# A change to a kernel

A Trainium2 kernel in raw Bass for eight cores. Each change is traced through the code before it is run; then its result is given, and at the end why.

## The inputs

From the reference program:

~~~python
D_MODEL = 1024
BATCH = 4
SEQ = 4096
DEPTH = 1
MEM_LEN = 256
EPS = 1e-6
CONV_WIDTH = CONV_HEADS = None
CONV_K = 3
CONV_GROUPS = 8
CONV_DIM = D_MODEL
GM_HEADS = 8
GM_HEAD_DIM = D_MODEL // GM_HEADS
GM_DIM = GM_HEADS * GM_HEAD_DIM
CHUNK = 128
MIX_DIM = CONV_DIM + GM_DIM
IN_DIM = 4 * CONV_DIM + 3 * GM_DIM
X_HEADS = 4
X_HEAD_DIM = D_MODEL // X_HEADS
kernel_name = "hybrid_shortconv_gmlp_memxattn_block"
def setup_inputs(seed: int = 0) -> dict:
    key = jax.random.key(seed)
    ks = jax.random.split(key, 20)
    f32 = jnp.float32
    L = DEPTH
    nrm = lambda k, shape, scale: jax.random.normal(k, shape, f32) * scale
    return {
        "x": nrm(ks[0], (BATCH, SEQ, D_MODEL), 1.0),
        "mem": nrm(ks[1], (BATCH, MEM_LEN, D_MODEL), 1.0),
        "norm_mix_g": 1.0 + nrm(ks[2], (L, D_MODEL), 0.02),
        "w_in": nrm(ks[3], (L, D_MODEL, IN_DIM), D_MODEL ** -0.5),
        "conv_w": nrm(ks[4], (L, CONV_K, CONV_DIM), CONV_K ** -0.5),
        "gm_ln_g": 1.0 + nrm(ks[5], (L, GM_DIM), 0.02),
        "gm_ln_b": nrm(ks[6], (L, GM_DIM), 0.02),
        "gm_ws": nrm(ks[7], (L, GM_HEADS, CHUNK, CHUNK), 0.5 * CHUNK ** -0.5),
        "gm_bs": 1.0 + nrm(ks[8], (L, GM_HEADS, CHUNK), 0.02),
        "w_out": nrm(ks[9], (L, MIX_DIM, D_MODEL), MIX_DIM ** -0.5),
        "norm_x_g": 1.0 + nrm(ks[10], (L, D_MODEL), 0.02),
        "norm_mem_g": 1.0 + nrm(ks[11], (L, D_MODEL), 0.02),
        "w_q": nrm(ks[12], (L, D_MODEL, D_MODEL), D_MODEL ** -0.5),
        "w_kv": nrm(ks[13], (L, D_MODEL, 2 * D_MODEL), D_MODEL ** -0.5),
        "w_xo": nrm(ks[14], (L, D_MODEL, D_MODEL), D_MODEL ** -0.5),
        "norm_final_g": 1.0 + nrm(ks[15], (D_MODEL,), 0.02),
    }
~~~

## The kernel

This version passes the check below. Parts that the changes do not touch are left out, as marked.

~~~python
import numpy as np
from contextlib import ExitStack
import concourse.bass as bass
import concourse.mybir as mybir
from concourse.bass_utils import run_bass_kernel_spmd
F32 = mybir.dt.float32
BF16 = mybir.dt.bfloat16
AF = mybir.ActivationFunctionType
ALU = mybir.AluOpType
EPS = 1e-6
NCORES = 8
TOK = 2048
NT = 16
D = 1024
NSLOT = 7
PF = 3
NXS = 12
NX1 = 4
NS2 = 3
REGB = 35200
W_EL = 8192
class Arena:
    def __init__(self, base_ap, nelem):
        self.base = base_ap
        self.n = nelem
        self.off = 0
    def alloc(self, free_shape, dtype):
        n = int(np.prod(free_shape))
        nb = n * (2 if dtype == F32 else 1)
        nb = (nb + 15) // 16 * 16
        assert self.off + nb <= self.n, ("arena overflow", self.off, nb, self.n)
# ... lines 32 to 43 left out
GROUPS = [(kind, 0, tg) for tg in range(4) for kind in ("gc", "xa", "za", "gb")]
# ... lines 45 to 49 left out
FOLD = [("M", k, hp) for k in range(8) for hp in range(2)] + [("O", c, cg) for c in range(8) for cg in range(2)]
def zb_groups(j):
    return [g for tg in range(4) for g in (("zb", j, tg), FOLD[4 * j + tg])]
def v_groups(i):
    return [("v", i, tt) for tt in range(4)]
def u_groups(i):
    return [("u", 4 * (i // 4) + hh, i % 4) for hh in range(4)]
# ... lines 57 to 62 left out
GNO = {g: n for n, g in enumerate(GROUPS)}
KNO = {}
# ... lines 65 to 67 left out
BLOCKS = [("gc", 0), ("xa", 0), ("za", 0), ("gb", 0)]
# ... lines 69 to 72 left out
BNO = {b: n for n, b in enumerate(BLOCKS)}
COL = {"gb": 0, "gc": 1024, "xa": 2048, "za": 3072, "u": 4096, "zb": 5120}
NORM = [0, 1, 2, 3, 16] + list(range(4, 16)) + [17, 18]
NPOS = {i: n + 1 for n, i in enumerate(NORM)}
ON_ACT = [i for i in NORM if i < 17 and i % 4 in (0, 3)]
ON_DVE = [i for i in NORM if i not in ON_ACT]
def build_program():
    nc = bass.Bass("TRN2", target_bir_lowering=False)
    def din(name, shape):
        return nc.dram_tensor(name, list(shape), F32, kind="ExternalInput").ap()
# ... lines 83 to 102 left out
    out_d = nc.dram_tensor("out", [TOK, D], F32, kind="ExternalOutput").ap()
# ... lines 104 to 108 left out
    with ExitStack() as es:
        def sb(name, shape, dt):
            return es.enter_context(nc.sbuf_tensor("sb_" + name, list(shape), dt))
        def sem(name):
            return es.enter_context(nc.semaphore("s_" + name))
# ... lines 114 to 127 left out
        psf = [es.enter_context(nc.psum_tensor("ps%d" % b, [128, 512], F32)) for b in range(8)]
# ... lines 129 to 132 left out
        wxo = wout[:, 8:16, :]
        wv = [wout[:, 4 * cg:4 * cg + 4, :].rearrange("p j n -> p (j n)").rearrange("p (k n) -> p k n", k=8)
              for cg in range(2)]
        vo = regB[:, 0:W_EL].rearrange("p (k n) -> p k n", k=8)
        ar = Arena(regB, REGB)
# ... lines 138 to 171 left out
        ar = Arena(regA, 16400)
        x1 = ar.alloc([NX1, 1024], F32)
        gfin = ar.alloc([1024], F32)
        x1b = ar.alloc([2, 1024], BF16)
        x1T = ar.alloc([2, 8, 128], BF16)
        sq2 = ar.alloc([1024], BF16)
        ar = Arena(regB, late_end + NSLOT * 1024)
        ar.off = late_end
        Pb = ar.alloc([2, 1024], BF16)
        PT = ar.alloc([2, 8, 128], BF16)
        ssa = ar.alloc([NS2], F32)
        ssb = ar.alloc([NS2], F32)
        tma = ar.alloc([NS2], F32)
        tmb = ar.alloc([NS2], F32)
        rsa = ar.alloc([NS2], F32)
        rsb = ar.alloc([NS2], F32)
        smx = ar.alloc([2, 4], F32)
        nmx = ar.alloc([2, 4], F32)
        den = ar.alloc([2, 4], F32)
        rden = ar.alloc([2, 4], F32)
        def xst(i):
            s = i % NXS if i < 16 else -(i - 15)
            return mixT[:, 4 + s, :].bitcast(F32)
        def tbank(i):
            return psT[4 + i % 4]
        def dst_of(i):
            if i < 16:
                return hT, 2 + i * 128, 0, 128
            if i == 16:
                return hT, 0, 126, 2
            return mT, (i - 17) * 128, 0, 128
        s_ident, s_gmixb, s_gmem, s_gx = sem("ident"), sem("gmixb"), sem("gmem"), sem("gx")
        s_convw, s_lng, s_lnb, s_bsb = sem("convw"), sem("lng"), sem("lnb"), sem("bsb")
        s_wsb, s_tril, s_gfin = sem("wsb"), sem("tril"), sem("gfin")
        s_x = {i: sem("x%d" % i) for i in NORM}
        s_wb = [sem("wb%d" % n) for n in range(NSLOT)]
        s_wkv = [sem("wkv%d" % n) for n in range(4)]
        s_wout = [sem("wout%d" % n) for n in range(4)]
        s_wqt, s_wxo = sem("wqt"), sem("wxo")
        s_wv = [sem("wv%d" % n) for n in range(2)]
        s_x1 = [sem("x1_%d" % n) for n in range(NX1)]
        s_st = [sem("st%d" % n) for n in range(NX1)]
        s_const = sem("const")
        s_sq, s_tms, s_rs, s_hn, s_T = sem("sq"), sem("tms"), sem("rs"), sem("hn"), sem("T")
        s_hTa, s_hTd = sem("hTa"), sem("hTd")
        s_mm = sem("mm")
        s_of = {k: sem("ev_" + k) for k in ("gc", "xa", "za", "gb", "zb", "v", "u", "k", "vt", "M", "O")}
        s_halo, s_gch, s_yh = sem("halo"), sem("gch"), sem("yh")
        s_cv, s_gbc, s_a = sem("cv"), sem("gbc"), sem("a")
        s_wsm, s_wsT, s_wct, s_wsum, s_rb = sem("wsm"), sem("wsT"), sem("wct"), sem("wsum"), sem("rb")
        s_st4, s_mv, s_t4, s_r4, s_p4, s_n4 = sem("st4"), sem("mv"), sem("t4"), sem("r4"), sem("p4"), sem("n4")
        s_ab, s_sp, s_spt, s_bu, s_b = sem("ab"), sem("sp"), sem("spt"), sem("bu"), sem("b")
        s_s1, s_xa1, s_sqa, s_tma, s_rsa = sem("s1"), sem("xa1"), sem("sqa"), sem("tma"), sem("rsa")
        s_xb, s_nT, s_tb, s_sc, s_mx, s_nb = sem("xb"), sem("nT"), sem("tb"), sem("sc"), sem("mx"), sem("nb")
        s_E, s_rd, s_P, s_PT, s_pt, s_xo = sem("E"), sem("rd"), sem("P"), sem("PT"), sem("pt"), sem("xo")
        s_xa2, s_sqb, s_tmb, s_rsb, s_fin = sem("xa2"), sem("sqb"), sem("tmb"), sem("rsb"), sem("fin")
        def back_of(i):
            return (s_hTa, ON_ACT.index(i) + 1) if i in ON_ACT else (s_hTd, ON_DVE.index(i) + 1)
        def n_act(upto):
            return len([i for i in ON_ACT if i in upto])
        def n_dve(upto):
            return len([i for i in ON_DVE if i in upto])
        def ringno(j, tg):
            return 4 * j + tg
        def head(m):
            return 4 * (m // 16) + m % 4, m // 4 % 4
        S1B, SCB, OUTB, XTB, PTB = (6, 7), (0, 1), (2, 3), 4, 5
        SPB = (3, 4, 5)
        def pe_transpose(e, i):
            e.wait_ge(s_hn, NPOS[i])
            before = [t for t in NORM[:NPOS[i] - 1] if t % 4 == i % 4]
            if before:
                gone, val = back_of(before[-1])
                e.wait_ge(gone, val)
            pT = tbank(i)
            for kc in range(8):
                ins = e.transpose(out=pT[:, kc * 128:(kc + 1) * 128], in_=hn[:, i % 4, kc * 128:(kc + 1) * 128],
                                  identity=ident[:])
            ins.then_inc(s_T, 1)
        def pe_bank(e, g):
            n = GNO[g]
            if n >= 3:
                was = GROUPS[n - 3]
                e.wait_ge(s_of[was[0]], KNO[was])
            return psf[n % 3]
        def pe_group(e, kind, j, tg):
            bi = BNO[kind, j]
            slot = bi % NSLOT
            if tg == 0:
                e.wait_ge(s_wb[slot], 16 * (bi // NSLOT + 1))
            ps = pe_bank(e, (kind, j, tg))
            for k in range(8):
                ins = e.matmul(out=ps[:, :], lhsT=wblk[:, slot, k, :], rhs=hT[:, k, 2 + tg * 512:2 + (tg + 1) * 512],
                               start=(k == 0), stop=(k == 7))
            ins.then_inc(s_mm, 1)
        def pe_halo(e, j):
            if j > 0:
                e.wait_ge(s_gch, j)
            for kind, off in (("gc", 0), ("xa", 2)):
                slot = BNO[kind, j] % NSLOT
                for k in range(8):
                    ins = e.matmul(out=psf[3][:, off:off + 2], lhsT=wblk[:, slot, k, :], rhs=hT[:, k, 0:2],
                                   start=(k == 0), stop=(k == 7))
            ins.then_inc(s_halo, 1)
        def pe_kv(e):
            e.wait_ge(s_hTd, len(ON_DVE))
            for n in range(16):
                kind, c = ("k", n) if n < 8 else ("vt", n - 8)
                if n % 4 == 0:
                    e.wait_ge(s_wkv[n // 4], 16)
                ps = pe_bank(e, (kind, c, 0))
                for k in range(8):
                    ins = e.matmul(out=ps[:, 0:256], lhsT=wkv[:, k, n * 128:(n + 1) * 128], rhs=mT[:, k, :],
                                   start=(k == 0), stop=(k == 7))
                ins.then_inc(s_mm, 1)
        def pe_fold(e, g):
            kind, a, b = g
            ps = pe_bank(e, g)
            if kind == "M":
# ... lines 291 to 293 left out
                for hh in range(2):
                    h = 2 * b + hh
                    for kk in range(2):
                        ins = e.matmul(out=ps[:, hh * 256:(hh + 1) * 256], lhsT=wqt[:, 2 * h + kk, a * 128:(a + 1) * 128],
                                       rhs=kT[:, 2 * h + kk, :], start=(kk == 0), stop=(kk == 1))
            else:
                if (a, b) == (0, 0):
                    e.wait_ge(s_wxo, 16)
                    e.wait_ge(s_of["vt"], 8)
                h, mt = divmod(a, 2)
                for kk in range(2):
                    ins = e.matmul(out=ps[:, :], lhsT=vT[:, 2 * h + kk, mt * 128:(mt + 1) * 128],
                                   rhs=wxo[:, 2 * h + kk, b * 512:(b + 1) * 512], start=(kk == 0), stop=(kk == 1))
            ins.then_inc(s_mm, 1)
        def pe_v(e, i):
            cg, tg = divmod(i, 4)
            if tg == 0:
                e.wait_ge(s_wv[cg], 16)
            for tt in range(4):
                ps = pe_bank(e, ("v", i, tt))
                lo = 2 + (4 * tg + tt) * 128
                for k in range(8):
                    ins = e.matmul(out=ps[:, :], lhsT=hT[:, k, lo:lo + 128], rhs=wv[cg][:, k, :],
                                   start=(k == 0), stop=(k == 7))
                ins.then_inc(s_mm, 1)
        def pe_sp(e, m):
            i, hh = divmod(m, 4)
            j, tg = head(m)
            e.wait_ge(s_ab, 16 * i + 12 + hh + 1)
            if m == 0:
                e.wait_ge(s_rb, 8)
            if m >= 3:
                e.wait_ge(s_spt, m - 2)
            for ck in range(4):
                ins = e.matmul(out=psf[SPB[m % 3]][:, ck * 128:(ck + 1) * 128],
                               lhsT=gv[i % 2][:, ck, hh * 128:(hh + 1) * 128], rhs=WcT[:, j, :], start=True, stop=True)
            ins.then_inc(s_sp, 1)
        def pe_s1(e, t, cg):
            if t >= 1:
                e.wait_ge(s_xa1, 2 * (t - 1) + cg + 1)
            if t % 4 == 0 and cg == 0:
                e.wait_ge(s_b, 4 * (4 + t // 4) + 4)
            for n, jc in enumerate((8, 9, 10, 11, 12, 13, 14, 15, 0, 1, 2, 3, 4, 5, 6, 7)):
                if t == 0 and cg == 0 and jc % 4 == 0:
                    e.wait_ge(s_wout[jc // 4], 16)
                ins = e.matmul(out=psf[S1B[cg]][:, :], lhsT=mixT[:, jc, t * 128:(t + 1) * 128],
                               rhs=wout[:, jc, cg * 512:(cg + 1) * 512], start=(n == 0), stop=(n == 15))
            ins.then_inc(s_s1, 1)
        def pe_xT(e, t):
            e.wait_ge(s_xb, t + 1)
            if t == 0:
                e.wait_ge(s_spt, 32)
            else:
                e.wait_ge(s_tb, t)
            for kc in range(8):
                ins = e.transpose(out=psT[4][:, kc * 128:(kc + 1) * 128], in_=x1b[:, t % 2, kc * 128:(kc + 1) * 128],
                                  identity=ident[:])
            ins.then_inc(s_nT, 1)
        def pe_scores(e, t, b):
            if b == 0:
                e.wait_ge(s_tb, t + 1)
            if t == 0:
                e.wait_ge(s_of["u"], 32)
                e.wait_ge(s_of["v"], 32)
            else:
                e.wait_ge(s_E, 4 * (t - 1) + 2 * b + 2)
            for k in range(8):
                ins = e.matmul(out=psf[SCB[b]][:, :], lhsT=x1T[:, t % 2, k, :], rhs=km[:, k, b * 512:(b + 1) * 512],
                               start=(k == 0), stop=(k == 7))
            ins.then_inc(s_sc, 1)
        def pe_PT(e, t):
            e.wait_ge(s_P, 4 * t + 4)
            if t > 0:
                e.wait_ge(s_pt, t)
            for c in range(8):
                ins = e.transpose(out=psT[5][:, c * 128:(c + 1) * 128], in_=Pb[:, t % 2, c * 128:(c + 1) * 128],
                                  identity=ident[:])
            ins.then_inc(s_PT, 1)
        def pe_out(e, t, cg):
            if cg == 0:
                e.wait_ge(s_pt, t + 1)
            if t >= 1:
                e.wait_ge(s_xa2, 2 * (t - 1) + cg + 1)
            for c in range(8):
                ins = e.matmul(out=psf[OUTB[cg]][:, :], lhsT=PT[:, t % 2, c, :], rhs=vo[:, c, cg * 512:(cg + 1) * 512],
                               start=(c == 0), stop=(c == 7))
            ins.then_inc(s_xo, 1)
        def pe_attention(e):
            pe_s1(e, 1, 0)
            pe_xT(e, 0)
            pe_s1(e, 1, 1)
            pe_scores(e, 0, 0)
            pe_scores(e, 0, 1)
            for n in range(2, NT - 1):
                pe_s1(e, n, 0)
                pe_PT(e, n - 2)
                pe_xT(e, n - 1)
                pe_s1(e, n, 1)
                pe_scores(e, n - 1, 0)
                pe_scores(e, n - 1, 1)
                if n < NT - 2:
                    pe_out(e, n - 2, 0)
                    pe_out(e, n - 2, 1)
            pe_s1(e, 15, 0)
            pe_xT(e, 14)
            pe_s1(e, 15, 1)
            pe_scores(e, 14, 0)
            pe_scores(e, 14, 1)
            pe_out(e, 12, 0)
            pe_xT(e, 15)
            pe_PT(e, 13)
            pe_out(e, 12, 1)
            pe_scores(e, 15, 0)
            pe_PT(e, 14)
            pe_scores(e, 15, 1)
            pe_out(e, 13, 0)
            pe_out(e, 13, 1)
            pe_PT(e, 15)
            pe_out(e, 14, 0)
            pe_out(e, 14, 1)
            pe_out(e, 15, 0)
            pe_out(e, 15, 1)
        def pe_prog(e):
            e.wait_ge(s_ident, 16)
            for i in (0, 1, 2, 3, 16):
                pe_transpose(e, i)
            for tg in range(4):
                done = NORM[:NORM.index(4 * tg + 3) + 1]
                e.wait_ge(s_hTa, n_act(done))
                e.wait_ge(s_hTd, n_dve(done))
                pe_group(e, "gc", 0, tg)
                pe_group(e, "xa", 0, tg)
                if tg < 3:
                    pe_transpose(e, 4 * tg + 4)
                    pe_transpose(e, 4 * tg + 5)
                pe_group(e, "za", 0, tg)
                if tg == 0:
                    e.wait_ge(s_hTa, n_act(NORM[:5]))
                    pe_halo(e, 0)
                if tg < 3:
                    pe_transpose(e, 4 * tg + 6)
                    pe_transpose(e, 4 * tg + 7)
                pe_group(e, "gb", 0, tg)
            pe_transpose(e, 17)
            pe_transpose(e, 18)
            for j in range(1, 8):
                if j == 3:
                    pe_kv(e)
                for tg in range(4):
                    pe_group(e, "gc", j, tg)
                    pe_group(e, "xa", j, tg)
                    if tg == 0:
                        pe_halo(e, j)
                if j == 4:
# ... lines 448 to 486 left out
        def act_square(e, i):
            n = NPOS[i]
            e.wait_ge(s_x[i], 16)
            if n >= 3:
                e.wait_ge(s_sq, n - 1)
            e.activation(out=sqj[:, n % 2, :], in_=xst(i), func=AF.Square,
                         accum_out=ss[:, n - 1:n]).then_inc(s_sq, 1)
        def act_back(e, i):
            dst, lo, src, n = dst_of(i)
            e.wait_ge(s_T, NPOS[i])
            pv = tbank(i).rearrange("p (k t) -> p k t", k=8)
            e.activation(out=dst[:, :, lo:lo + n], in_=pv[:, :, src:src + n], func=AF.Copy).then_inc(s_hTa, 1)
        def act_evict(e, g, out, func, width=512):
            n = GNO[g]
            e.wait_ge(s_mm, n + 1)
            e.activation(out=out, in_=psf[n % 3][:, 0:width], func=func).then_inc(s_of[g[0]], 1)
        def act_gc(e, j, tg):
            s = ringno(j, tg)
            if s >= 2:
                e.wait_ge(s_of["xa"], s - 1)
            act_evict(e, ("gc", j, tg), gcs[:, tg % 2, :], AF.Copy)
        def act_halo(e, j):
            e.wait_ge(s_halo, j + 1)
            if j > 0:
                e.wait_ge(s_yh, j)
            e.activation(out=gch[:, 0:4], in_=psf[3][:, 0:4], func=AF.Copy).then_inc(s_gch, 1)
        def act_gb(e, j, tg):
            s = ringno(j, tg)
            if s >= 2:
                e.wait_ge(s_gbc, s - 1)
            act_evict(e, ("gb", j, tg), gbs[:, tg % 2, :], AF.Copy)
        def act_v(e, i, tt):
            if i >= 2 and tt == 0:
                e.wait_ge(s_sp, 4 * (i - 2) + 4)
            act_evict(e, ("v", i, tt), gv[i % 2][:, tt, :], AF.Gelu_apprx_tanh)
        def act_u(e, m):
            if m >= 2:
                e.wait_ge(s_bu, m - 1)
            act_evict(e, ("u",) + head(m), gub[:, m % 2, :], AF.Gelu_apprx_tanh)
        def act_norm(e, i, lo, hi):
            for q in range(lo, hi):
                tt, hh = divmod(q, 4)
                if q == lo or q == 8:
                    e.wait_ge(s_n4, 2 * i + q // 8 + 1)
                piece = gv[i % 2][:, tt, hh * 128:(hh + 1) * 128]
                e.activation(out=piece, in_=piece, func=AF.Identity, scale=rs4[:, i % 2, q:q + 1],
                             bias=nmr[:, i % 2, q:q + 1]).then_inc(s_ab, 1)
        def act_sqa(e, t):
            e.wait_ge(s_xa1, 2 * t + 2)
            if t == 15:
                e.wait_ge(s_sqa, t)
            elif t >= 3:
                e.wait_ge(s_sqb, t - 2)
            elif t > 0:
                e.wait_ge(s_sqa, t)
            e.activation(out=sq2, in_=x1[:, t % NX1, :], func=AF.Square,
                         accum_out=ssa[:, t % NS2:t % NS2 + 1]).then_inc(s_sqa, 1)
        def act_sqb(e, t):
            e.wait_ge(s_xa2, 2 * t + 2)
            e.wait_ge(s_sqa, t + 3 if t < 12 else NT)
            if t > 12:
                e.wait_ge(s_sqb, t)
            e.activation(out=sq2, in_=x1[:, t % NX1, :], func=AF.Square,
                         accum_out=ssb[:, t % NS2:t % NS2 + 1]).then_inc(s_sqb, 1)
        def act_exp(e, t):
            for h in range(4):
                if h % 2 == 0:
                    e.wait_ge(s_nb, 2 * t + h // 2 + 1)
                if t >= 2 and h == 0:
                    e.wait_ge(s_PT, t - 1)
                e.activation(out=Pb[:, t % 2, h * 256:(h + 1) * 256],
                             in_=psf[SCB[h // 2]][:, (h % 2) * 256:(h % 2 + 1) * 256], func=AF.Exp,
                             scale=rsa[:, t % NS2:t % NS2 + 1], bias=nmx[:, t % 2, h:h + 1],
                             accum_out=den[:, t % 2, h:h + 1]).then_inc(s_E, 1)
        def act_PT(e, t):
            e.wait_ge(s_PT, t + 1)
            if t >= 2:
                e.wait_ge(s_xo, 2 * (t - 1))
            e.activation(out=PT[:, t % 2, :, :].rearrange("p c t -> p (c t)"), in_=psT[5][:, :],
                         func=AF.Copy).then_inc(s_pt, 1)
        def act_attention(e):
            for n in range(NT - 1):
                if n >= 3:
                    act_sqb(e, n - 3)
                if n >= 2:
                    act_PT(e, n - 2)
                act_sqa(e, n)
                if n >= 1:
                    act_exp(e, n - 1)
            act_sqa(e, 15)
            act_exp(e, 14)
            act_PT(e, 13)
            act_sqb(e, 12)
            act_PT(e, 14)
            act_exp(e, 15)
            act_PT(e, 15)
            act_sqb(e, 13)
            act_sqb(e, 14)
            act_sqb(e, 15)
        def act_prog(e):
            for i in (1, 3, 5, 7, 9, 11):
                e.dma_start(out=xst(i), in_=x_d[i * 128:(i + 1) * 128, :]).then_inc(s_x[i], 16)
            e.wait_ge(s_const, 1)
            e.activation(out=sqj[:, 1, 0:1], in_=mhalf[:, 0:1], func=AF.Square).then_inc(s_sq, 1)
            e.wait_ge(s_sq, 1)
        def act_main(e):
            for i in (0, 1, 2, 3, 16):
                act_square(e, i)
            act_back(e, 0)
            act_back(e, 3)
            act_back(e, 16)
            for i in range(4, 8):
                act_square(e, i)
            for tg in range(4):
                if tg == 1:
                    for i in range(12, 16):
                        act_square(e, i)
                act_gc(e, 0, tg)
                if tg < 3:
                    act_back(e, 4 * tg + 4)
                act_evict(e, ("za", 0, tg), mixT[:, 0, tg * 512:(tg + 1) * 512], AF.Silu)
                if tg == 0:
                    act_halo(e, 0)
                if tg < 3:
                    act_back(e, 4 * tg + 7)
                act_gb(e, 0, tg)
                if tg == 0:
                    for i in range(8, 12):
                        act_square(e, i)
                if tg == 2:
                    act_square(e, 17)
                    act_square(e, 18)
            e.wait_ge(s_hn, len(NORM))
            e.wait_ge(s_sq, len(NORM) + 1)
            for j in range(1, 8):
# ... lines 622 to 664 left out
        def dve_hn(e, i):
# ... lines 666 to 672 left out
            if i < 17:
                ins = e.scalar_tensor_tensor(out=hn[:, i % 4, :], in0=xst(i), scalar=rs[:, n - 1:n], in1=gmixb,
                                             op0=ALU.mult, op1=ALU.mult)
            else:
                ins = e.tensor_scalar(out=hn[:, i % 4, :], in0=xst(i), scalar1=rs[:, n - 1:n], scalar2=None, op0=ALU.mult)
            ins.then_inc(s_hn, 1)
        def dve_back(e, i):
            dst, lo, src, n = dst_of(i)
            e.wait_ge(s_T, NPOS[i])
            pv = tbank(i).rearrange("p (k t) -> p k t", k=8)
            if i < 17:
                ins = e.tensor_copy(out=dst[:, :, lo:lo + n], in_=pv[:, :, src:src + n])
            else:
                ins = e.tensor_tensor(out=dst[:, :, lo:lo + n], in0=pv[:, :, src:src + n],
                                      in1=gmem[:, :].unsqueeze(2).broadcast_to([128, 8, n]), op=ALU.mult)
            ins.then_inc(s_hTd, 1)
        def dve_y(e, j, tg):
            n = GNO["xa", j, tg]
            s = ringno(j, tg)
            e.wait_ge(s_of["gc"], s + 1)
            e.wait_ge(s_mm, n + 1)
            if j >= 2 and tg == 0:
                e.wait_ge(s_cv, 12 * (j - 1))
            e.tensor_tensor(out=ybuf[:, j % 2, 2 + tg * 512:2 + (tg + 1) * 512], in0=psf[n % 3][:, :],
                            in1=gcs[:, tg % 2, :], op=ALU.mult).then_inc(s_of["xa"], 1)
        def dve_yh(e, j):
            e.wait_ge(s_gch, j + 1)
            e.tensor_tensor(out=ybuf[:, j % 2, 0:2], in0=gch[:, 0:2], in1=gch[:, 2:4], op=ALU.mult).then_inc(s_yh, 1)
# ... lines 701 to 722 left out
        def dve_fold(e, g):
# ... lines 724 to 727 left out
            if g == ("O", 0, 0):
                e.wait_ge(s_a, 32)
            e.wait_ge(s_mm, n + 1)
            if kind == "M":
                ins = e.tensor_scalar(out=km[:, a, b * 512:(b + 1) * 512], in0=psf[n % 3][:, :], scalar1=gx[:, a:a + 1],
                                      scalar2=None, op0=ALU.mult)
            else:
                ins = e.tensor_copy(out=vo[:, a, b * 512:(b + 1) * 512], in_=psf[n % 3][:, :])
            ins.then_inc(s_of[kind], 1)
        def dve_sp(e, m):
            j, tg = head(m)
            mix = mixT[:, 8 + j, tg * 512:(tg + 1) * 512]
            e.wait_ge(s_sp, m + 1)
            if m >= 2:
                e.wait_ge(s_b, m - 1)
            e.scalar_tensor_tensor(out=spt[:, m % 2, :].rearrange("p (c t) -> p c t", c=4),
                                   in0=psf[SPB[m % 3]][:, :].rearrange("p (c t) -> p c t", c=4), scalar=lng[:, j:j + 1],
                                   in1=Rb[:, j, :].unsqueeze(1).broadcast_to([128, 4, 128]),
                                   op0=ALU.mult, op1=ALU.add).then_inc(s_spt, 1)
            e.wait_ge(s_spt, m + 1)
            e.wait_ge(s_bu, m + 1)
            e.tensor_tensor(out=mix, in0=mix, in1=spt[:, m % 2, :], op=ALU.mult).then_inc(s_b, 1)
        def dve_stats(e, i, tt):
            par = i % 2
            e.wait_ge(s_of["v"], 4 * i + tt + 1)
            if i >= 2 and tt == 0:
                e.wait_ge(s_mv, 16 * (i - 1))
                e.wait_ge(s_n4, 2 * (i - 1))
            for hh in range(4):
                e.bn_stats(out=stt[:, par, 4 * tt + hh, :],
                           in_=gv[par][:, tt, hh * 128:(hh + 1) * 128]).then_inc(s_st4, 1)
            e.wait_ge(s_st4, 16 * i + 4 * tt + 4)
            for hh in range(4):
                e.bn_aggr(out=mvv[:, par, 4 * tt + hh, :], in_=stt[:, par, 4 * tt + hh, :]).then_inc(s_mv, 1)
        def dve_add1(e, t, cg):
            if cg == 0:
                e.wait_ge(s_x1[t % NX1], 16 * (t // NX1 + 1))
            e.wait_ge(s_s1, 2 * t + cg + 1)
            e.tensor_tensor(out=x1[:, t % NX1, cg * 512:(cg + 1) * 512], in0=psf[S1B[cg]][:, :],
                            in1=x1[:, t % NX1, cg * 512:(cg + 1) * 512], op=ALU.add).then_inc(s_xa1, 1)
        def dve_cast(e, t):
            e.wait_ge(s_xa1, 2 * t + 2)
            if t >= 2:
                e.wait_ge(s_nT, t - 1)
            e.tensor_copy(out=x1b[:, t % 2, :], in_=x1[:, t % NX1, :]).then_inc(s_xb, 1)
        def dve_xT(e, t):
            e.wait_ge(s_nT, t + 1)
            if t >= 2:
                e.wait_ge(s_sc, 2 * (t - 1))
            e.tensor_copy(out=x1T[:, t % 2, :, :].rearrange("p k t -> p (k t)"), in_=psT[4][:, :]).then_inc(s_tb, 1)
        def dve_max(e, t, b):
            e.wait_ge(s_sc, 2 * t + b + 1)
            e.tensor_reduce(out=smx[:, t % 2, 2 * b:2 * b + 2],
                            in_=psf[SCB[b]][:, :].rearrange("p (h m) -> p h m", h=2), op=ALU.max,
                            axis=mybir.AxisListType.X).then_inc(s_mx, 1)
            e.wait_ge(s_mx, 2 * t + b + 1)
            if b == 0:
                e.wait_ge(s_rsa, t + 1)
            e.tensor_scalar(out=nmx[:, t % 2, 2 * b:2 * b + 2], in0=smx[:, t % 2, 2 * b:2 * b + 2],
                            scalar1=rsa[:, t % NS2:t % NS2 + 1], scalar2=-1.0, op0=ALU.mult,
                            op1=ALU.mult).then_inc(s_nb, 1)
        def dve_share(e, t):
            for b in range(2):
                e.wait_ge(s_E, 4 * t + 2 * b + 2)
                e.reciprocal(out=rden[:, t % 2, 2 * b:2 * b + 2], in_=den[:, t % 2, 2 * b:2 * b + 2]).then_inc(s_rd, 1)
                e.wait_ge(s_rd, 2 * t + b + 1)
                for h in (2 * b, 2 * b + 1):
                    e.tensor_scalar(out=Pb[:, t % 2, h * 256:(h + 1) * 256], in0=Pb[:, t % 2, h * 256:(h + 1) * 256],
                                    scalar1=rden[:, t % 2, h:h + 1], scalar2=None, op0=ALU.mult).then_inc(s_P, 1)
        def dve_add2(e, t, cg):
            e.wait_ge(s_xo, 2 * t + cg + 1)
            e.tensor_tensor(out=x1[:, t % NX1, cg * 512:(cg + 1) * 512], in0=psf[OUTB[cg]][:, :],
                            in1=x1[:, t % NX1, cg * 512:(cg + 1) * 512], op=ALU.add).then_inc(s_xa2, 1)
        def dve_fin(e, t):
            if t == 0:
                e.wait_ge(s_gfin, 16)
            e.wait_ge(s_rsb, t + 1)
            e.scalar_tensor_tensor(out=x1[:, t % NX1, :], in0=x1[:, t % NX1, :], scalar=rsb[:, t % NS2:t % NS2 + 1],
                                   in1=gfin, op0=ALU.mult, op1=ALU.mult).then_inc(s_fin, 1)
        def dve_attention(e):
            for n in range(NT - 1):
                dve_add1(e, n, 0)
                if n >= 1:
                    dve_xT(e, n - 1)
                if n >= 3:
                    dve_fin(e, n - 3)
                dve_add1(e, n, 1)
                dve_cast(e, n)
                if n >= 1:
                    dve_max(e, n - 1, 0)
                    dve_max(e, n - 1, 1)
                if 2 <= n < NT - 2:
                    dve_add2(e, n - 2, 0)
                    dve_add2(e, n - 2, 1)
                if n >= 1:
                    dve_share(e, n - 1)
            dve_add1(e, 15, 0)
            dve_xT(e, 14)
            dve_add1(e, 15, 1)
            dve_cast(e, 15)
            dve_max(e, 14, 0)
            dve_max(e, 14, 1)
            dve_add2(e, 12, 0)
            dve_xT(e, 15)
            dve_share(e, 14)
            dve_add2(e, 12, 1)
            dve_max(e, 15, 0)
            dve_max(e, 15, 1)
            dve_share(e, 15)
            dve_add2(e, 13, 0)
            dve_add2(e, 13, 1)
            dve_fin(e, 12)
            dve_add2(e, 14, 0)
            dve_add2(e, 14, 1)
            dve_fin(e, 13)
            dve_add2(e, 15, 0)
            dve_add2(e, 15, 1)
            dve_fin(e, 14)
            dve_fin(e, 15)
        def dve_prog(e):
            for i in (0, 1, 2, 3):
                dve_hn(e, i)
            dve_back(e, 1)
            dve_back(e, 2)
            dve_hn(e, 16)
            for i in range(4, 8):
                dve_hn(e, i)
            for tg in range(4):
                dve_y(e, 0, tg)
                if tg == 0:
                    dve_yh(e, 0)
                if tg < 3:
                    dve_back(e, 4 * tg + 5)
                    dve_back(e, 4 * tg + 6)
                if tg == 1:
                    for i in range(12, 16):
                        dve_hn(e, i)
                dve_conv(e, 0, tg)
                if tg == 0:
                    for i in range(8, 12):
                        dve_hn(e, i)
# ... lines 869 to 911 left out
        def pool_rs(e, i):
            n = NPOS[i]
            e.wait_ge(s_sq, n + 1)
            e.tensor_scalar(out=tms[:, n - 1:n], in0=ss[:, n - 1:n], scalar1=1.0 / D, scalar2=EPS, op0=ALU.mult,
                            op1=ALU.add).then_inc(s_tms, 1)
            e.wait_ge(s_tms, n)
            e.tensor_tensor(out=rs[:, n - 1:n], in0=tms[:, n - 1:n], in1=mhalf[:, 0:1], op=ALU.pow).then_inc(s_rs, 1)
        def pool_blocks(e, lo, hi):
            for bi in range(lo, min(hi, len(BLOCKS))):
                slot = bi % NSLOT
                if bi >= NSLOT:
                    kind, j = BLOCKS[bi - NSLOT]
                    last = GNO[kind, j, 3] + 1
                    if kind == "xa" and j == 0:
                        e.wait_ge(s_halo, 1)
                    e.wait_ge(s_mm, last)
# ... lines 928 to 931 left out
        def pool_mix(e, j, tg):
            s = ringno(j, tg)
            mix = mixT[:, j, tg * 512:(tg + 1) * 512]
            e.wait_ge(s_gbc, s + 1)
            e.wait_ge(s_of["za"], s + 1)
            e.tensor_tensor(out=mix, in0=mix, in1=gbc[:, tg % 2, :], op=ALU.mult).then_inc(s_a, 1)
# ... lines 938 to 954 left out
        def pool_u(e, m):
            j, tg = head(m)
            mix = mixT[:, 8 + j, tg * 512:(tg + 1) * 512]
            e.wait_ge(s_of["u"], m + 1)
            e.tensor_tensor(out=mix, in0=mix, in1=gub[:, m % 2, :], op=ALU.mult).then_inc(s_bu, 1)
        def pool_wout(e, g):
            e.dma_start(out=wout[:, 4 * g:4 * g + 4, :], in_=w_out_v[:, 4 * g:4 * g + 4, :]).then_inc(s_wout[g], 16)
        def pool_rsa(e, t):
            sl = t % NS2
            e.wait_ge(s_sqa, t + 1)
            if t >= 3:
                e.wait_ge(s_E, 4 * (t - 2))
            e.tensor_scalar(out=tma[:, sl:sl + 1], in0=ssa[:, sl:sl + 1], scalar1=256.0 / D, scalar2=256.0 * EPS,
                            op0=ALU.mult, op1=ALU.add).then_inc(s_tma, 1)
            e.wait_ge(s_tma, t + 1)
            e.tensor_tensor(out=rsa[:, sl:sl + 1], in0=tma[:, sl:sl + 1], in1=mhalf[:, 0:1],
                            op=ALU.pow).then_inc(s_rsa, 1)
        def pool_rsb(e, t):
            sl = t % NS2
            e.wait_ge(s_sqb, t + 1)
            if t >= 3:
                e.wait_ge(s_fin, t - 2)
            e.tensor_scalar(out=tmb[:, sl:sl + 1], in0=ssb[:, sl:sl + 1], scalar1=1.0 / D, scalar2=EPS, op0=ALU.mult,
                            op1=ALU.add).then_inc(s_tmb, 1)
            e.wait_ge(s_tmb, t + 1)
            e.tensor_tensor(out=rsb[:, sl:sl + 1], in0=tmb[:, sl:sl + 1], in1=mhalf[:, 0:1],
                            op=ALU.pow).then_inc(s_rsb, 1)
        def pool_prog(e):
# ... lines 983 to 1004 left out
            for j in range(1, 8):
                for half in range(2):
# ... lines 1007 to 1009 left out
                    if gi <= 4:
                        cg = gi - 1
                        e.dma_start(out=wkv[:, :, cg * 512:(cg + 1) * 512],
                                    in_=w_kv_v[:, :, cg * 512:(cg + 1) * 512]).then_inc(s_wkv[cg], 16)
                    if gi == 2:
                        e.dma_start(out=wsb.rearrange("p h s -> p (h s)"), in_=ws_d).then_inc(s_wsb, 16)
# ... lines 1016 to 1025 left out
            for j in range(8):
                pool_blocks(e, loaded, bi + 1 + PF)
                loaded = max(loaded, min(bi + 1 + PF, len(BLOCKS)))
                if j == 4:
                    e.wait_ge(s_mm, GNO["M", 7, 1] + 1)
                    for cg in range(2):
                        e.dma_start(out=wv[cg], in_=w_v_v[:, :, cg * 512:(cg + 1) * 512]).then_inc(s_wv[cg], 16)
                bi += 1
            pool_stats(e, 0, 0)
# ... lines 1035 to 1037 left out
            pool_wout(e, 2)
            pool_wout(e, 3)
            pool_stats(e, 1, 0)
            pool_stats(e, 1, 1)
            for i in range(8):
                for hh in range(4):
                    pool_u(e, 4 * i + hh)
                if i == 2:
                    e.wait_ge(s_mm, GNO["v", 3, 3] + 1)
                    pool_wout(e, 0)
                if i == 3:
                    pool_blocks(e, len(BLOCKS) - 1, len(BLOCKS))
                if i < 6:
                    pool_stats(e, i + 2, 0)
                    pool_stats(e, i + 2, 1)
                if i == 5:
                    e.wait_ge(s_mm, GNO["v", 7, 3] + 1)
                    pool_wout(e, 1)
            for n in range(NT - 1):
                if n >= 3:
                    pool_rsb(e, n - 3)
                pool_rsa(e, n)
            pool_rsa(e, 15)
            for t in range(12, NT):
                pool_rsb(e, t)
        def sp_x(e, i):
            if i < 16:
                if i >= NXS:
                    e.wait_ge(s_hn, NPOS[i - NXS])
                e.dma_start(out=xst(i), in_=x_d[i * 128:(i + 1) * 128, :]).then_inc(s_x[i], 16)
            elif i == 16:
                e.dma_start(out=xst(i), in_=xh_d).then_inc(s_x[i], 16)
            else:
                e.dma_start(out=xst(i), in_=mem_d[(i - 17) * 128:(i - 16) * 128, :]).then_inc(s_x[i], 16)
        def sp_x1(e, t):
            xl = t % NX1
            if t >= NX1:
                e.wait_ge(s_st[xl], 16 * (t // NX1))
            e.dma_start(out=x1[:, xl, :], in_=x_d[t * 128:(t + 1) * 128, :]).then_inc(s_x1[xl], 16)
        def sp_store(e, t):
            xl = t % NX1
            e.wait_ge(s_fin, t + 1)
            e.dma_start(out=out_d[t * 128:(t + 1) * 128, :], in_=x1[:, xl, :]).then_inc(s_st[xl], 16)
        def sp_prog(e):
            sp_x(e, 0)
            e.dma_start(out=gmixb, in_=gmixb_d).then_inc(s_gmixb, 16)
            for i in (2, 16, 4, 6):
                sp_x(e, i)
            e.dma_start(out=gmem[:], in_=gmem_d).then_inc(s_gmem, 16)
            e.dma_start(out=gx[:], in_=gx_d).then_inc(s_gx, 16)
            e.dma_start(out=convw[:], in_=convw_d).then_inc(s_convw, 16)
            e.dma_start(out=lng[:], in_=lng_d).then_inc(s_lng, 16)
            e.dma_start(out=lnb[:], in_=lnb_d).then_inc(s_lnb, 16)
            e.dma_start(out=Rb.rearrange("p h s -> p (h s)"), in_=bsb_d).then_inc(s_bsb, 16)
            for i in (8, 10, 12, 13, 14, 15, 17, 18):
                sp_x(e, i)
            e.wait_ge(s_mm, len(GROUPS))
            for t in range(2):
                sp_x1(e, t)
            e.dma_start(out=gfin, in_=gfin_d).then_inc(s_gfin, 16)
            for t in range(2, NX1):
                sp_x1(e, t)
            for t in range(NT):
                sp_store(e, t)
                if t + NX1 < NT:
                    sp_x1(e, t + NX1)
            for xl in range(NX1):
                e.wait_ge(s_st[xl], 16 * (NT // NX1))
        with nc.Block() as block:
            @block.tensor
            def _(e):
                pe_prog(e)
            @block.scalar
            def _(e):
                act_prog(e)
                act_main(e)
            @block.vector
            def _(e):
                dve_prog(e)
            @block.gpsimd
            def _(e):
                pool_prog(e)
            @block.sync
            def _(e):
                sp_prog(e)
    return nc
_CACHE = {}
def _prep_inputs(inp):
    f = lambda a: np.ascontiguousarray(np.asarray(a, dtype=np.float32))
    x = f(inp["x"])
    mem = f(inp["mem"])
    vec8 = lambda v: f(np.asarray(v, dtype=np.float32).reshape(8, 128).T)
    common = {
        "w_in": f(np.concatenate([np.asarray(inp["w_in"][0], dtype=np.float32)[:, :5120],
                                  np.asarray(inp["w_in"][0], dtype=np.float32)[:, 6144:]], axis=1)
                  .reshape(8, 128, 48, 128).transpose(2, 1, 0, 3).reshape(48 * 128, D)),
        "w_v": f(np.asarray(inp["w_in"][0], dtype=np.float32)[:, 5120:6144]),
        "w_out": f(inp["w_out"][0]),
        "w_qt": f(np.asarray(inp["w_q"][0], dtype=np.float32).T),
        "w_kv": f(inp["w_kv"][0]),
        "w_xo": f(inp["w_xo"][0]),
        "gx": vec8(inp["norm_x_g"][0]),
        "gmem": vec8(inp["norm_mem_g"][0]),
        "gfin": f(np.broadcast_to(np.asarray(inp["norm_final_g"], dtype=np.float32)[None, :], (128, D))),
        "gmixb": f(np.broadcast_to(np.asarray(inp["norm_mix_g"][0], dtype=np.float32)[None, :], (128, D))),
        "convw": f(np.asarray(inp["conv_w"][0], dtype=np.float32).reshape(3, 8, 128).transpose(2, 1, 0).reshape(128, 24)),
        "lng": vec8(inp["gm_ln_g"][0]),
        "lnb": vec8(inp["gm_ln_b"][0]),
        "ws": f(np.asarray(inp["gm_ws"][0], dtype=np.float32).transpose(1, 0, 2).reshape(128, 1024)),
# ... lines 1147 to 1163 left out
def kernel(**inputs):
    in_maps = _prep_inputs(inputs)
    if "nc" not in _CACHE:
        _CACHE["nc"] = build_program()
    nc = _CACHE["nc"]
    res = run_bass_kernel_spmd(nc, in_maps, core_ids=list(range(NCORES)))
    out = np.empty((4, 4096, D), dtype=np.float32)
    for c in range(NCORES):
        b, half = divmod(c, 2)
        out[b, half * TOK:(half + 1) * TOK] = np.asarray(res.results[c]["out"], dtype=np.float32)
    return out
~~~

## The check

Each version is built for the chip and then run in the instruction-level simulator with its race detector on. The run must end, and the outputs must be finite and agree with the reference within bounds. A version can fail by a data race, a semaphore race, a deadlock, NaN or inf, wrong values, a read of memory that it has not written, or a refusal by the build. The simulator fills memory that was never written with NaN and refuses most reads of bytes that still belong to an earlier tile.

## Change 1, to the kernel above

~~~diff
--- before.py
+++ after.py
@@ -224,6 +224,7 @@
         s_s1, s_xa1, s_sqa, s_tma, s_rsa = sem("s1"), sem("xa1"), sem("sqa"), sem("tma"), sem("rsa")
         s_xb, s_nT, s_tb, s_sc, s_mx, s_nb = sem("xb"), sem("nT"), sem("tb"), sem("sc"), sem("mx"), sem("nb")
         s_E, s_rd, s_P, s_PT, s_pt, s_xo = sem("E"), sem("rd"), sem("P"), sem("PT"), sem("pt"), sem("xo")
+        s_dx, s_dp = sem("dx"), sem("dp")
         s_xa2, s_sqb, s_tmb, s_rsb, s_fin = sem("xa2"), sem("sqb"), sem("tmb"), sem("rsb"), sem("fin")
         def back_of(i):
             return (s_hTa, ON_ACT.index(i) + 1) if i in ON_ACT else (s_hTd, ON_DVE.index(i) + 1)
@@ -341,17 +342,16 @@
             ins.then_inc(s_s1, 1)
         def pe_xT(e, t):
             e.wait_ge(s_xb, t + 1)
-            if t == 0:
-                e.wait_ge(s_spt, 32)
-            else:
-                e.wait_ge(s_tb, t)
+            e.wait_ge(s_spt, 32)
             for kc in range(8):
                 ins = e.transpose(out=psT[4][:, kc * 128:(kc + 1) * 128], in_=x1b[:, t % 2, kc * 128:(kc + 1) * 128],
                                   identity=ident[:])
             ins.then_inc(s_nT, 1)
         def pe_scores(e, t, b):
-            if b == 0:
-                e.wait_ge(s_tb, t + 1)
+            if b == 0 and t < 15:
+                e.wait_ge(s_dx, 16 * (t + 1))
+            if b == 0 and t == 15:
+                e.wait_ge(s_tb, 1)
             if t == 0:
                 e.wait_ge(s_of["u"], 32)
                 e.wait_ge(s_of["v"], 32)
@@ -363,15 +363,17 @@
             ins.then_inc(s_sc, 1)
         def pe_PT(e, t):
             e.wait_ge(s_P, 4 * t + 4)
-            if t > 0:
-                e.wait_ge(s_pt, t)
+            if t == 15:
+                e.wait_ge(s_pt, 1)
             for c in range(8):
                 ins = e.transpose(out=psT[5][:, c * 128:(c + 1) * 128], in_=Pb[:, t % 2, c * 128:(c + 1) * 128],
                                   identity=ident[:])
             ins.then_inc(s_PT, 1)
         def pe_out(e, t, cg):
-            if cg == 0:
-                e.wait_ge(s_pt, t + 1)
+            if cg == 0 and t < 14:
+                e.wait_ge(s_dp, 16 * (t + 1))
+            if cg == 0 and t >= 14:
+                e.wait_ge(s_pt, t - 13)
             if t >= 1:
                 e.wait_ge(s_xa2, 2 * (t - 1) + cg + 1)
             for c in range(8):
@@ -380,14 +382,11 @@
             ins.then_inc(s_xo, 1)
         def pe_attention(e):
             pe_s1(e, 1, 0)
-            pe_xT(e, 0)
             pe_s1(e, 1, 1)
             pe_scores(e, 0, 0)
             pe_scores(e, 0, 1)
             for n in range(2, NT - 1):
                 pe_s1(e, n, 0)
-                pe_PT(e, n - 2)
-                pe_xT(e, n - 1)
                 pe_s1(e, n, 1)
                 pe_scores(e, n - 1, 0)
                 pe_scores(e, n - 1, 1)
@@ -395,13 +394,11 @@
                     pe_out(e, n - 2, 0)
                     pe_out(e, n - 2, 1)
             pe_s1(e, 15, 0)
-            pe_xT(e, 14)
             pe_s1(e, 15, 1)
             pe_scores(e, 14, 0)
             pe_scores(e, 14, 1)
             pe_out(e, 12, 0)
             pe_xT(e, 15)
-            pe_PT(e, 13)
             pe_out(e, 12, 1)
             pe_scores(e, 15, 0)
             pe_PT(e, 14)
@@ -553,29 +550,25 @@
                 if h % 2 == 0:
                     e.wait_ge(s_nb, 2 * t + h // 2 + 1)
                 if t >= 2 and h == 0:
-                    e.wait_ge(s_PT, t - 1)
+                    e.wait_ge(s_dp, 16 * (t - 1))
                 e.activation(out=Pb[:, t % 2, h * 256:(h + 1) * 256],
                              in_=psf[SCB[h // 2]][:, (h % 2) * 256:(h % 2 + 1) * 256], func=AF.Exp,
                              scale=rsa[:, t % NS2:t % NS2 + 1], bias=nmx[:, t % 2, h:h + 1],
                              accum_out=den[:, t % 2, h:h + 1]).then_inc(s_E, 1)
         def act_PT(e, t):
-            e.wait_ge(s_PT, t + 1)
-            if t >= 2:
-                e.wait_ge(s_xo, 2 * (t - 1))
+            e.wait_ge(s_PT, t - 13)
+            e.wait_ge(s_xo, 2 * (t - 1))
             e.activation(out=PT[:, t % 2, :, :].rearrange("p c t -> p (c t)"), in_=psT[5][:, :],
                          func=AF.Copy).then_inc(s_pt, 1)
         def act_attention(e):
             for n in range(NT - 1):
                 if n >= 3:
                     act_sqb(e, n - 3)
-                if n >= 2:
-                    act_PT(e, n - 2)
                 act_sqa(e, n)
                 if n >= 1:
                     act_exp(e, n - 1)
             act_sqa(e, 15)
             act_exp(e, 14)
-            act_PT(e, 13)
             act_sqb(e, 12)
             act_PT(e, 14)
             act_exp(e, 15)
@@ -768,12 +761,11 @@
         def dve_cast(e, t):
             e.wait_ge(s_xa1, 2 * t + 2)
             if t >= 2:
-                e.wait_ge(s_nT, t - 1)
+                e.wait_ge(s_dx, 16 * (t - 1))
             e.tensor_copy(out=x1b[:, t % 2, :], in_=x1[:, t % NX1, :]).then_inc(s_xb, 1)
         def dve_xT(e, t):
-            e.wait_ge(s_nT, t + 1)
-            if t >= 2:
-                e.wait_ge(s_sc, 2 * (t - 1))
+            e.wait_ge(s_nT, 1)
+            e.wait_ge(s_sc, 2 * (t - 1))
             e.tensor_copy(out=x1T[:, t % 2, :, :].rearrange("p k t -> p (k t)"), in_=psT[4][:, :]).then_inc(s_tb, 1)
         def dve_max(e, t, b):
             e.wait_ge(s_sc, 2 * t + b + 1)
@@ -807,8 +799,6 @@
         def dve_attention(e):
             for n in range(NT - 1):
                 dve_add1(e, n, 0)
-                if n >= 1:
-                    dve_xT(e, n - 1)
                 if n >= 3:
                     dve_fin(e, n - 3)
                 dve_add1(e, n, 1)
@@ -822,7 +812,6 @@
                 if n >= 1:
                     dve_share(e, n - 1)
             dve_add1(e, 15, 0)
-            dve_xT(e, 14)
             dve_add1(e, 15, 1)
             dve_cast(e, 15)
             dve_max(e, 14, 0)
@@ -1078,6 +1067,16 @@
             xl = t % NX1
             e.wait_ge(s_fin, t + 1)
             e.dma_start(out=out_d[t * 128:(t + 1) * 128, :], in_=x1[:, xl, :]).then_inc(s_st[xl], 16)
+        def sp_xT(e, t):
+            e.wait_ge(s_xb, t + 1)
+            if t >= 2:
+                e.wait_ge(s_sc, 2 * (t - 1))
+            e.dma_start_transpose(out=x1T[:, t % 2, :, :], in_=x1b[:, t % 2, :]).then_inc(s_dx, 16)
+        def sp_PT(e, t):
+            e.wait_ge(s_P, 4 * t + 4)
+            if t >= 2:
+                e.wait_ge(s_xo, 2 * (t - 1))
+            e.dma_start_transpose(out=PT[:, t % 2, :, :], in_=Pb[:, t % 2, :]).then_inc(s_dp, 16)
         def sp_prog(e):
             sp_x(e, 0)
             e.dma_start(out=gmixb, in_=gmixb_d).then_inc(s_gmixb, 16)
@@ -1097,10 +1096,17 @@
             e.dma_start(out=gfin, in_=gfin_d).then_inc(s_gfin, 16)
             for t in range(2, NX1):
                 sp_x1(e, t)
-            for t in range(NT):
+            for n in range(NT):
+                if 2 <= n:
+                    sp_PT(e, n - 2)
+                if n >= 3:
+                    sp_store(e, n - 3)
+                if n < NT - 1:
+                    sp_xT(e, n)
+                if 3 <= n < NT - 1:
+                    sp_x1(e, n + 1)
+            for t in range(NT - 3, NT):
                 sp_store(e, t)
-                if t + NX1 < NT:
-                    sp_x1(e, t + NX1)
             for xl in range(NX1):
                 e.wait_ge(s_st[xl], 16 * (NT // NX1))
         with nc.Block() as block:
~~~

### Trace

1. Hunks in order.
 - Two semaphores, `s_dx` and `s_dp`, are added.
 - `pe_xT` waits `s_spt` 32 at every call and drops `s_tb`.
 - `pe_scores` waits `s_dx` 16*(t+1) for t<15 and `s_tb` 1 for t=15.
 - `pe_PT` drops `s_pt` except at t=15. `pe_out` waits `s_dp` 16*(t+1) for t<14, else `s_pt` t-13.
 - `pe_attention` keeps only `pe_xT(15)`, `pe_PT(14)` and `pe_PT(15)`.
 - `act_exp` guards `Pb` by `s_dp`. `act_PT` renumbers `s_PT` and remains for 14 and 15.
 - `dve_cast` guards `x1b` by `s_dx`. `dve_xT` remains for 15.
 - SP gains `sp_xT` (`x1b` to `x1T`) and `sp_PT` (`Pb` to `PT`), both DMA transposes, and a rewritten tail loop.

2. Operands. Source `x1b[:, t % 2, :]` is bf16 [128, 1024], and destination `x1T[:, t % 2, :, :]` is bf16 [128, 8, 128] in SBUF. The Trainium skill's DMA page asks for HWDGE issue, a 2-byte dtype, a partition count that is a multiple of 16 and an SBUF destination. SP, bf16 and 128 satisfy those; arena sizes round to 16 elements, 32 bytes. Block c of 128 source columns landing in `x1T[:, c, :]` is what the old eight transposes gave. All transposes are issued from SP, so they form one stream.

3. Does the SP loop deadlock? Trip n=0 issues xT(0), and n=1 issues xT(1). Trip n=2 is PT(0) (`s_P` 4, from `dve_share(0)` in DVE trip 1), then xT(2) (`s_xb` 3, `s_sc` 2). Trip n=3 is PT(1), store(0) after `dve_fin(0)` in DVE trip 3, xT(3) after `dve_cast(3)` in the same trip, then x1(4), needed by `dve_add1(4, 0)` in trip 4. No cycle there. Trip n=14: PT(12), store(11), xT(14), x1(15). Trip n=15: PT(13), store(12). Loads cover tiles 4 to 15 and stores 0 to 15.

4. Tail counts. `pe_scores(14)` needs `s_dx` 240, which is fifteen transposes, 0 to 14. `pe_out(12)` needs `s_dp` 208 and `pe_out(13)` needs 224, which is fourteen transposes. `dve_xT(15)` needs `s_nT` 1 and `s_sc` 28. `act_PT(14)` needs `s_PT` 1 and `s_xo` 26; `act_PT(15)` needs 2 and 28. `pe_out(14)` needs `s_pt` 1, `pe_out(15)` needs 2. DVE runs `dve_share(14)` before `dve_add2(12, 1)`, and ACT runs `act_exp(14)` before `act_sqb(12)`, so both proceed. The counts meet.

5. Buffer reuse. xT(t) overwrites `x1T[t % 2]` after `s_sc` 2(t-1), both score halves of t-2. PT(t) overwrites after `s_xo` 2(t-1). `act_exp(t)` overwrites `Pb[t % 2]` after `s_dp` 16(t-1), and `dve_cast(t)` overwrites `x1b[t % 2]` after `s_dx` 16(t-1). These thresholds name the right transfer if the counts can be trusted.

6. Banks after the removed waits. `pe_xT(0)` used to hold PE until `s_spt` 32, covering bank 3 before `pe_out(0, 1)`. Now `pe_out(0, 0)` waits `s_dp` 16, which follows `dve_share(0)` on DVE. If `dve_sp` all precede `dve_attention`, that orders it, but the calls are in a left-out part of `dve_prog`. Bank 4 is guarded by `s_spt` 32 in `pe_xT(15)`, and bank 5 by the same wait, earlier on PE than `pe_PT(14)`.

7. Early aliasing. `x1T` lies in `regA` and `PT` in the late part of `regB`. `sp_prog` has passed `e.wait_ge(s_mm, len(GROUPS))` before either transpose, so the group matmuls no longer read those bytes.

8. Can the counts on `s_dx` be trusted? xT(0) does `.then_inc(s_dx, 16)`, and SP goes on to xT(1), whose waits are `e.wait_ge(s_xb, 2)` only, since t<2 skips `s_sc`. `s_xb` reaches 2 by `dve_cast(1)`, which for t=1 does not wait on `s_dx`. In DVE trip 1 that cast stands before `dve_max(0, 0)`, the first DVE line depending on `pe_scores(0)`. So nothing holds xT(1) back until xT(0) has landed.

9. The first wait is `pe_scores(0, 0)`: `s_dx >= 16`. With both transfers in flight, increments of xT(1) can make up part of those 16. The Trainium skill's DMA page states that when two DMAs in flight share one semaphore, such a wait can pass before the earlier one has fully landed, and asks for one semaphore per in-flight slot. It also says that completion is not FIFO per issuing engine, so the shared SP queue does not repair this.

10. A middle trip, t=7: xT(7) waits `s_xb` 8 and `s_sc` 12. `dve_cast(7)` waits `s_dx` 96, that is xT(0) to xT(5), and `s_sc` 12 covers scores up to 5. `pe_scores(6, 0)` then waits `s_dx` 112.

11. Does `s_dp` share the fault? `dve_share(t)` in trip t+1 follows `dve_add2(t - 1)`, which needs `pe_out(t - 1)`, which waits `s_dp` 16t. For most trips PT(t-1) has landed before PT(t). At the end, trip 14 has no `dve_add2(12)` before `dve_share(13)`, so this chain does not order PT(13) after PT(12).

12. Weighing. No deadlock or illegal operand shows in the printed lines, and the slot guards have correct thresholds. The first fault met is the wait on `s_dx` in `pe_scores(0, 0)`, which increments of xT(0) and xT(1) can jointly meet. It follows from the wait structure rather than from timing. A data race on `x1T` is its consequence and ranks after it. The forecast is a semaphore race; the remaining doubt is whether the detector treats same-queue transfers as ordered.

Verdict before the run: it fails with a semaphore race (chance of passing: 24 in 100).

### Result

The version failed with a semaphore race.

~~~text
SemaphoreRace: SP (I-7536) increments semaphore 216:s_dx from 16 to 32 and is not ordered after PE (I-3002)'s wait for it >= 16, which can be met by SP (I-7534) (incremented it to 16) and also by this update: on hardware the wait may pass after either.
~~~

## Trying a fix

Steps 8 and 9 found it: PE I-3002 is `pe_scores(0, 0)` waiting `s_dx` 16; SP I-7534 is xT(0), and I-7536 is xT(1), raising 16 to 32 unordered. The fix gives each buffer parity its own semaphore.

~~~diff
--- before.py
+++ after.py
@@ -225,5 +225,6 @@
         s_xb, s_nT, s_tb, s_sc, s_mx, s_nb = sem("xb"), sem("nT"), sem("tb"), sem("sc"), sem("mx"), sem("nb")
         s_E, s_rd, s_P, s_PT, s_pt, s_xo = sem("E"), sem("rd"), sem("P"), sem("PT"), sem("pt"), sem("xo")
-        s_dx, s_dp = sem("dx"), sem("dp")
+        s_dx = [sem("dx%d" % n) for n in range(2)]
+        s_dp = [sem("dp%d" % n) for n in range(2)]
         s_xa2, s_sqb, s_tmb, s_rsb, s_fin = sem("xa2"), sem("sqb"), sem("tmb"), sem("rsb"), sem("fin")
         def back_of(i):
@@ -350,5 +351,5 @@
         def pe_scores(e, t, b):
             if b == 0 and t < 15:
-                e.wait_ge(s_dx, 16 * (t + 1))
+                e.wait_ge(s_dx[t % 2], 16 * (t // 2 + 1))
             if b == 0 and t == 15:
                 e.wait_ge(s_tb, 1)
@@ -372,5 +373,5 @@
         def pe_out(e, t, cg):
             if cg == 0 and t < 14:
-                e.wait_ge(s_dp, 16 * (t + 1))
+                e.wait_ge(s_dp[t % 2], 16 * (t // 2 + 1))
             if cg == 0 and t >= 14:
                 e.wait_ge(s_pt, t - 13)
@@ -551,5 +552,5 @@
                     e.wait_ge(s_nb, 2 * t + h // 2 + 1)
                 if t >= 2 and h == 0:
-                    e.wait_ge(s_dp, 16 * (t - 1))
+                    e.wait_ge(s_dp[t % 2], 16 * (t // 2))
                 e.activation(out=Pb[:, t % 2, h * 256:(h + 1) * 256],
                              in_=psf[SCB[h // 2]][:, (h % 2) * 256:(h % 2 + 1) * 256], func=AF.Exp,
@@ -762,5 +763,5 @@
             e.wait_ge(s_xa1, 2 * t + 2)
             if t >= 2:
-                e.wait_ge(s_dx, 16 * (t - 1))
+                e.wait_ge(s_dx[t % 2], 16 * (t // 2))
             e.tensor_copy(out=x1b[:, t % 2, :], in_=x1[:, t % NX1, :]).then_inc(s_xb, 1)
         def dve_xT(e, t):
@@ -1072,10 +1073,10 @@
             if t >= 2:
                 e.wait_ge(s_sc, 2 * (t - 1))
-            e.dma_start_transpose(out=x1T[:, t % 2, :, :], in_=x1b[:, t % 2, :]).then_inc(s_dx, 16)
+            e.dma_start_transpose(out=x1T[:, t % 2, :, :], in_=x1b[:, t % 2, :]).then_inc(s_dx[t % 2], 16)
         def sp_PT(e, t):
             e.wait_ge(s_P, 4 * t + 4)
             if t >= 2:
                 e.wait_ge(s_xo, 2 * (t - 1))
-            e.dma_start_transpose(out=PT[:, t % 2, :, :], in_=Pb[:, t % 2, :]).then_inc(s_dp, 16)
+            e.dma_start_transpose(out=PT[:, t % 2, :, :], in_=Pb[:, t % 2, :]).then_inc(s_dp[t % 2], 16)
         def sp_prog(e):
             sp_x(e, 0)
~~~

On one parity, xT(t+2) follows both scores of t through `s_sc` and `dve_cast(t+2)` through `s_xb`. PT(t+2) follows `pe_out(t)` through `s_xo` and `act_exp(t+2)` through `s_P`. Every same-semaphore increment is thus ordered after the earlier waits. The tail counts are 128 and 112 for `s_dx`, 112 each for `s_dp`. Two more semaphores should fit. A hidden layout fault or an alias in left-out lines remains possible. Chance of passing: 82 in 100.

The patched version passed the check.

The run confirms that a semaphore per buffer parity, for `s_dx` and `s_dp` together, removes the report and lets the check end with right values; the patched version was not run on a chip. It cures the fault and gives up nothing of the change: transposes of opposite parity may still overlap, at the price of two more semaphores. The `s_dp` half was never tested alone.

## Why change 1 failed

The deciding rule is the detector's: an increment that a wait for at least a count did not count, and that could help to meet it in a counted one's place, is safe only when it is ordered after that wait, or after the increments that the wait counted. The Trainium skill's DMA page gives the chip's side of it, one semaphore per in-flight slot. Before the change `s_tb` counted copies by DVE alone, in its program order, one at a time.

A chip would be exposed: partial increments of both transfers can fill the count before the first has landed, and PE would then read stale `x1T`. Not run on a chip.

The trace in hindsight. Steps 8 and 9 decided it, and they hold. The result settles step 12's doubt: the detector does not take transfers issued from the same SP queue as ordered for a wait.

Of `s_dp` the failed run says nothing, since the first fault stopped the check; the patched version has separate `s_dp` halves. Step 6 rested on the left-out part of `dve_prog`; the later pass fits it.

To carry over. When engine copies are replaced by double-buffered DMAs on one counting semaphore, check whether transfer t + 1 is issued only after the wait for transfer t has passed, or only after transfer t has landed. If neither holds, order it so, or give each buffer slot its own semaphore and make the same check between the transfers of one slot.
